# A change to a kernel

A Trainium2 kernel in raw Bass. Each change is traced through the code before it is run; then its result is given, and at the end why.

## The inputs

From the reference program:

~~~python
D_MODEL = 1024
BATCH = 1
SEQ = 256
DEPTH = 2
N_MIXERS = 2
D_FF = 4 * D_MODEL
RMS_EPS = 1e-6
NEG_INF = -1e30
GDN_HEADS = D_MODEL // 128
GDN_DK = 128
GDN_DV = 128
GDN_CONV = 5
GDN_CHUNK = 64
GDN_QKV = GDN_HEADS * (2 * GDN_DK + GDN_DV)
GDN_IN = GDN_QKV + GDN_HEADS * GDN_DV + 4 * GDN_HEADS
DSWA_CONFIGS = ((128, 1), (512, 4), (2048, 16))
DSWA_HEADS_PER_GROUP = 6
DSWA_HEAD_DIM = 64
DSWA_HEADS = len(DSWA_CONFIGS) * DSWA_HEADS_PER_GROUP
DSWA_WIDTH = DSWA_HEADS * DSWA_HEAD_DIM
REL_BUCKETS = 32
REL_MAX_DIST = 1024
N_LAYERS_A = (DEPTH + 1) // 2
N_LAYERS_B = DEPTH // 2
N_HEADS_MLA = 8
QK_NOPE = 64
QK_ROPE = 32
V_HEAD = 64
Q_RANK = 384
KV_RANK = 256
ROPE_THETA = 10000.0
Q_BLOCK = 128
MLA_WIDTH = N_HEADS_MLA * V_HEAD
POOL_WINDOWS = (2, 4, 8, 16)
POOL_GROUPS = 4
POOL_GROUP = 128
POOL_WIDTH = POOL_GROUPS * POOL_GROUP
POOL_OUT_GROUP = D_MODEL // POOL_GROUPS
CONV_HEADS = 8
CONV_HEAD_DIM = 64
CONV_WIDTH = CONV_HEADS * CONV_HEAD_DIM
CONV_K = 3
def setup_inputs(seed=0):
    out = dict(first_inputs(seed))
    for name, value in second_inputs(seed + 1).items():
        if name != "x":
            out[name + "_2"] = value
    return out
def setup_inputs(seed=0):
    import zlib
    import numpy as np
    out = dict(_drawn_inputs(seed))
    spreads = {}
    factors = {'rel_bias': 5.699,
     'gdn_norm_w': 3.651,
     'b_mod_2': 3.316,
     'b_gate_2': 8.0,
     'q_norm_g_2': 8.0,
     'w_uq_2': 2.718,
     'kv_norm_g_2': 8.0,
     'pool_scale_2': 5.067,
     'norm2_g_2': 3.663}
    for name, (base, spread) in spreads.items():
        noise = np.random.default_rng([zlib.crc32(name.encode()), seed]).standard_normal(out[name].shape)
        drawn = base * np.exp(spread * noise) if base else spread * noise
        out[name] = __import__('jax').numpy.asarray(drawn.astype(out[name].dtype))
    for name, factor in factors.items():
        out[name] = (out[name] * factor).astype(out[name].dtype)
    return out
~~~

## The kernel

This version passes the check below. Parts that the changes do not touch are left out, as marked.

~~~python
from contextlib import ExitStack
import math
import numpy as np
import concourse.bass as bass
from concourse import mybir
ALU = mybir.AluOpType
ACT = mybir.ActivationFunctionType
F32 = mybir.dt.float32
F32R = mybir.dt.float32r
I32 = mybir.dt.int32
U32 = mybir.dt.uint32
U8 = mybir.dt.uint8
AX = mybir.AxisListType.X
P = 128
D = 1024
KC = D // P
T = 256
TT = T // P
# ... lines 19 to 34 left out
NE, CAP, FF = 16, 32, 1024
# ... lines 36 to 49 left out
PM_AT = {"b_mod_2": 0, "norm1_g_2": 96, "norm2_g_2": 112}
CREDITED = ("s4_mm", "expert_done", "he_ready", "ys_out")
RING = 6
# ... lines 53 to 60 left out
SEC_UNITS = 18 + 6 * NE
# ... lines 62 to 73 left out
MOD_UNITS = ([U_MLP[0] + 5 + 3 * j for j in range(6)] + [U_SIN + at for at in S_MOD]
# ... lines 75 to 121 left out
def program(nc, A, out, stop=None):
    with ExitStack() as ctx:
        sb = lambda n, s, d=F32: ctx.enter_context(nc.sbuf_tensor(n, s, d))
        sems = {}
        def sem(n):
            if n not in sems:
                sems[n] = ctx.enter_context(nc.semaphore(n))
            return sems[n]
# ... lines 130 to 136 left out
        X = sb("x_resid", [P, TT, D])
        XN, XN_R = both("x_normed", [P, TT, D])
# ... lines 139 to 146 left out
        ar, ar_r = both("arena", [P, 20480])
# ... lines 148 to 153 left out
        freq, tokid = base[:, 2 * P:2 * P + 16], base[:, 2 * P + 16:2 * P + 18]
        class Carve:
            def __init__(self, at=0):
                self.at = at
            def __call__(self, *shape, parts=P):
                n = int(np.prod(shape))
                v = ar[0:parts, self.at:self.at + n]
                self.at += n
                assert self.at <= 20480, self.at
# ... lines 163 to 169 left out
        def bank(b, n=512):
            return PS[:, b, 0:n]
# ... lines 172 to 177 left out
        Z = c(TT, D)
# ... lines 179 to 184 left out
        GC = c(2, 2, 8)
        EG = c(2, 2, 8)
        KD_S = c(2, 2, 8)
        TOT = c(2, 2, 8)
        RQK = c(TT, 16)
        RQV = c(TT, 16)
        DTB = c(16); ALOG = c(16)
        SPT = c(6, 32)
        top = c.at
        CP = c(3, 260)
        CV = c(3, T)
        OA = Carve(top)
        O_ACC = OA(TT, GH, P)
        GJ = OA.at
        lanes = []
        for _ in range(2):
            lanes.append(dict(DT=OA(4, P), KD=OA(4, 2, P), Tm=OA(4, P), U=OA(4, P)))
        SST = OA(4, P)
        VN = OA(4, P)
        R1 = OA(4, P)
        c = Carve(0)
        HALF = SLOT // 2
        WH = [ar_r[:, x * HALF:(x + 1) * HALF] for x in range(4)]
        HTH_R = ar_r[:, 4 * HALF:5 * HALF].rearrange("p (a b) -> p a b", b=T)
        c.at = 14336
        RL = [c(TT, 512), c(TT, 512)]
        MT_R = ar_r[:, c.at:c.at + 1024].rearrange("p (a b) -> p a b", b=T)
        MT = c(4, T)
        MTH_R = ar_r[:, c.at:c.at + 1024].rearrange("p (a b) -> p a b", b=T)
        c(4, T)
        MA = [c(1024), c(1024)]
        c.at = 10240
        FGR = c(1024)
        c = Carve(0)
        SQKT = c(18, T)
        SV = c(TT, SH * SE)
        SP_ = c(2, TT, 512)
        SPT2 = c(2, 2, 512)
        NMX = c(2, TT); MX = c(2, TT); SM = c(2, TT)
        c.at = 11264
        RV = c(NREL); RMK = c(NREL); ROH = c(NREL); RTB = c(SH)
        SOT = c(9, T)
        c.at = 16384
        TZ = c(2, TT, 512)
        assert c.at <= 18432
        c = Carve(0)
        POOLM = c(TT, 4, T)
        WPOOL = c(4, T)
# ... lines 233 to 238 stand in the diff
        KRR = c(TT, ROPE)
        CQT = c(5, T)
        turned_at = c.at
        MQ = c(TT, MH, DQK)
        MK = c(TT, MH, DQK)
        assert c.at == turned_at + 3072
        MV = c(TT, MH, VH)
        RT = c(4, P)
        PU = c(TT, 512)
        MIXT = c(4, T)
        BCT = c(4, T)
        OT = c(4, T)
        MSM = c(MH, 2); MNM = c(MH, 2); SS2 = c(4); VAR2 = c(4); RS2 = c(4)
        q_at = c.at
        QT = c(MH, T)
        KT = c(MH, T)
        c = Carve(sec_top)
        MP = c(2, T); MP2 = c(2, T)
        c2 = Carve(c.at)
        MPT = [CQT[:, 0:2, :], CQT[:, 2:4, :]]
        c = Carve(q_at)
        CX = c(4, T)
        CZ = c(4, 258)
        c = Carve(turned_at)
        MG = c(KC, T)
        SG = c(2, T)
# ... lines 265 to 270 stand in the diff
        RM = c(TT); RSM = c(TT); RIN = c(TT)
        AT = c(T); AT2 = c(T)
        VALS = c(CAP); IDXF = c(CAP)
        BD = c(2, NE * CAP)
        XGE = c(KC, CAP)
        SREP = c(TT, 4, CAP)
        S4 = c(T)
        SILG = c(T)
        HE = c(T)
        HTE = c(2, P)
        YS = c(2, 512)
        zero1 = sb("zero", [P, 1])[:]
        GCOL = sb("gate_cols", [P, 16])[:]
        SCL = sb("norm_scale", [P, KC])[:]
        BIA = sb("norm_shift", [P, KC])[:]
        LC = sb("layer_cols", [P, 49])[:]
        PSC, BG, CW, QKG = LC[:, 0:8], LC[:, 8:32], LC[:, 32:44], LC[:, 44:49]
        IDXU = sb("topk_index", [16, CAP], U32)
        POSI = sb("pos_i", [P, TT], I32)
        nlev_ = len(LEVELS)
        small_at = lambda l, i: XN[:, 0, (l * 4 + i) * P:(l * 4 + i + 1) * P].rearrange("p (h c) -> p h c", c=Q32)
        small = [dict(AN=small_at(l, 0), Tm=small_at(l, 1), U=small_at(l, 2), PP=small_at(l, 3)) for l in range(2)]
        quads = [slice(Q32 * b, Q32 * (b + 1)) for b in range(4)]
        ajunk = sb("act_junk", [P, 1])
        eps = sb("eps", [P, 1])
        JUNK = lanes[0]["DT"][:, 0]
        GJUNK = ar[:, GJ:GJ + 1024].rearrange("p (t h e) -> p t h e", t=TT, e=P)
        YA = XN[:, 1, :].rearrange("p (t n) -> p t n", t=TT)
        YB = XN[:, 0, :].rearrange("p (t n) -> p t n", t=TT)
        MSTAGE = ar[:, GJ + 512:GJ + 512 + NMASK]
        w_full = [sem(f"w_full{i}") for i in range(RING)]
        w_free = [sem(f"w_free{i}") for i in range(RING)]
        def full(eng, n, turns=0):
            eng.wait_ge(w_full[n % RING], (turns + (n // RING + 1)) * 16)
        def colof(name, i):
            return COLS[:, COL[name] + i:COL[name] + i + 1]
        block = ctx.enter_context(nc.Block())
        FGR2 = GR
        @block.sync
        def _(sp):
            def load(n, src, turns=0, parts=P):
                if n >= RING:
                    sp.wait_ge(w_free[n % RING], turns + n // RING)
                a, b = src.shape[1], src.shape[2]
                dst = ring[n % RING][0:parts, 0:a * b].rearrange("p (a b) -> p a b", b=b)
                sp.dma_start(dst, src).then_inc(w_full[n % RING], 16)
            def dump(n):
                sp.wait_ge(sem("x_ready"), n)
# ... lines 319 to 323 left out
            for n, group in enumerate(ROWS):
                at = 0
                for name, cnt in group:
# ... lines 327 to 329 left out
                    sp.dma_start(XN[at:at + cnt, 1, n * P:(n + 1) * P],
                                 flat.rearrange("(r w) -> r w", w=P)).then_inc(sem("params_in"), 16)
                    at += cnt
            sp.dma_start(X[:], A["x"][0].rearrange("(t p) d -> p t d", p=P)).then_inc(sem("x_in"), 16)
            load(0, cols(A["gdn_w_in"][0], 0, 512))
            for name, width in (("b_mod_2", 96), ("norm1_g_2", 16), ("norm2_g_2", 16)):
                at = PM_AT[name]
                sp.dma_start(PMC[:, at:at + width].rearrange("p (m k) -> p m k", k=KC),
# ... lines 338 to 375 left out
            for at in range(24):
                if at in S_MOD:
                    mod(6 + S_MOD.index(at))
                    continue
                u = S_AT.index(at)
# ... lines 381 to 388 left out
            with sp.Fori(0, NL) as L:
# ... lines 390 to 411 left out
                with sp.Fori(0, NE) as e:
# ... lines 413 to 435 left out
        def _(pe):
            mm = nc.tensor.matmul
            def by_rows(t):
                return XN[:, t, :].rearrange("p (q k) -> p k q", k=KC)
            def used(ins, n):
                ins.then_inc(w_free[n % RING], 1)
            def norm(k, pm=False):
                pe.wait_ge(sem("xn0"), k + 1)
                for t in range(TT):
                    if t == 1:
                        pe.wait_ge(sem("xn1"), k + 1)
                    for dc in range(KC):
                        o = pair(4 + dc // 2, P)[:, (dc % 2) * 2 + t]
                        ins = nc.tensor.transpose(o, by_rows(t)[:, dc] if pm else XN[:, t, dc * P:(dc + 1) * P], ident)
# ... lines 450 to 452 left out
            def norm_split(k, t):
                pe.wait_ge(sem(f"xn{t}"), k + 1)
                for dc in range(KC):
                    ins = nc.tensor.transpose(PS[:, 4 + 2 * t + dc // 4, (dc % 4) * P:(dc % 4 + 1) * P],
                                              XN[:, t, dc * P:(dc + 1) * P], ident)
# ... lines 458 to 467 left out
            for n, group in enumerate(ROWS):
                cnt = sum(x for _, x in group)
                ins = nc.tensor.transpose(PS[:, 3, n * P:n * P + cnt], XN[0:cnt, 1, n * P:(n + 1) * P], ident[0:cnt, 0:cnt])
# ... lines 471 to 473 left out
            def qkv(ch):
# ... lines 475 to 479 left out
                for k in range(KC):
                    ins = mm(bank(ch % 4, T), W(n, 512)[:, k, (ch % 4) * P:(ch % 4 + 1) * P], HT[:, k, :],
# ... lines 482 to 503 left out
            def gate_step(it, k):
# ... lines 505 to 507 left out
                ins = mm(bank(3), HT[:, k, t * P:(t + 1) * P], W(U_Z + u, 512)[:, k, :],
# ... lines 509 to 647 left out
            for b in range(4):
# ... lines 649 to 653 left out
                for kk in range(4):
                    ins = mm(bank(b), Z[:, t, kk * P:(kk + 1) * P], W(U_GOUT, D)[:, kk, h * 512:(h + 1) * 512],
# ... lines 656 to 663 left out
            def rows_product(n, turns, lhs, first, last):
# ... lines 665 to 667 left out
                for kk, b in order:
                    t, h = b // 2, b % 2
                    ins = mm(bank(b), lhs[:, kk, t * P:(t + 1) * P], W(n, D)[:, kk, h * 512:(h + 1) * 512],
# ... lines 671 to 677 left out
            def mlp(l, k_norm):
# ... lines 679 to 686 left out
                def up(u, t, b):
# ... lines 688 to 691 left out
                    for hf in range(2):
                        wh, wl = parts(i, hf)
                        for kk in range(4):
# ... lines 695 to 698 left out
                            ins = three(bank(b), HTH_R[:, k, ts], HT_R[:, k, ts], wh[:, c], wl[:, c], k == 0, k == KC - 1)
# ... lines 700 to 705 left out
                def down(u, first, last, m=None):
# ... lines 707 to 713 left out
                    for b, k in order:
                        t, h = b // 2, b % 2
                        if halves_[k // 2] is None:
                            halves_[1] = parts(i, 1)
                        wh, wl = halves_[k // 2]
                        c = slice((k % 2) * D + h * 512, (k % 2) * D + (h + 1) * 512)
                        ts = slice(t * P, (t + 1) * P)
                        ins = three(bank(b), MTH_R[:, k, ts], MT_R[:, k, ts], wh[:, c], wl[:, c], first and k == 0, last and k == 3)
# ... lines 722 to 725 left out
                        if (b, k) == (3, 1) and m is not None:
# ... lines 727 to 764 left out
            def chunk(n):
# ... lines 766 to 770 left out
                for k in range(KC):
                    ins = mm(bank(n % 4, T), W(u, SCOLS)[:, k, (n % 3) * P:(n % 3 + 1) * P], HT[:, k, :],
# ... lines 773 to 777 left out
            def values(g, t):
# ... lines 779 to 785 left out
                for k in range(KC):
                    ins = mm(bank(t, SCOLS), HT[:, k, :].rearrange("p (m s) -> p s m", s=2)[:, t], W(n, SCOLS)[:, k, :],
# ... lines 788 to 834 left out
            def out_steps(i, a, z):
# ... lines 836 to 840 left out
                for b, kk in order[a:z]:
                    t, h = b // 2, b % 2
                    ins = mm(bank(b), SOT[:, 3 * kk + i, t * P:(t + 1) * P], W(n, D)[:, kk, h * 512:(h + 1) * 512],
# ... lines 844 to 894 left out
            with pe.Fori(0, NL) as L:
# ... lines 896 to 899 left out
                def tok(n, w, b):
                    full(pe, u2 + n, tu)
                    for t in range(TT):
                        for k in range(KC):
                            ins = mm(bank(b + t, w), HT[:, k, t * P:(t + 1) * P], W(u2 + n, w)[:, k, :],
# ... lines 905 to 942 left out
                for t in range(TT):
                    for h in range(2):
                        for k in range(3):
                            ins = mm(bank(4 + 2 * t + h, 384), CQT[:, k, t * P:(t + 1) * P], W(u2 + V_UQ, 768)[:, k, h * 384:(h + 1) * 384],
# ... lines 947 to 950 left out
                for t in range(TT):
                    for h in range(2):
                        for k in range(2):
                            ins = mm(bank(2 * t + h), CQT[:, 3 + k, t * P:(t + 1) * P], W(u2 + V_UKV, D)[:, k, h * 512:(h + 1) * 512],
# ... lines 955 to 970 left out
                def gate(s):
# ... lines 972 to 980 left out
                    else:
# ... lines 982 to 984 left out
                        for k in range(4):
                            ins = mm(o[:, 1], W(wu, D)[:, k, dc * P:(dc + 1) * P], (OT, BCT)[b // 2][:, k, :],
# ... lines 987 to 1011 left out
                        for t in range(TT):
                            for kt in range(TT):
                                ins = nc.tensor.transpose(pair(2 + g % 2, T)[:, kt, t * P:(t + 1) * P],
                                                          (MP, MP2)[g % 2][:, t, kt * P:(kt + 1) * P], ident)
                        ins.then_inc(sem("p_turned"), 1)
                    if h < MH - 1:
                        gate(2 * h + 1)
                    if h >= 2:
                        g = h - 2
                        pe.wait_ge(sem("pt_out"), L * 8 + g + 1 + NTRI)
                        lo = 64 * (g % 2)
                        for kt in range(TT):
                            ins = mm(pair(4 + g // 4, T)[lo:lo + 64, (g // 2) % 2], MV[:, kt, g, :], MPT[g % 2][:, kt, :],
                                     start=kt == 0, stop=kt == 1, skip_group_check=True)
                        if g % 4 == 3:
                            ins.then_inc(sem("m_pv"), 1)
                gate(15)
                pe.wait_ge(sem("ot_out"), L * 2 + 2)
                for s in range(16, 24):
                    gate(s)
                def spread(ins_col, b, name):
                    for dc in range(KC):
                        ins = mm(pair(b + dc // 4, P)[:, dc % 4], GCOL[:, ins_col + dc:ins_col + dc + 1].to_broadcast([P, P]), ident,
                                 start=True, stop=True, skip_group_check=True)
                    ins.then_inc(sem("spread"), 1)
                pe.wait_ge(sem("gcol"), L + 1)
                spread(0, 4, "g1")
                pe.wait_ge(sem("merge"), L * 24 + 24)
                for u in range(2):
                    rows_product(u2 + V_OUT + u, tu, MG[:, 4 * u:4 * u + 4, :], u == 0, u == 1)
                norm(L * 2 + 5, True)
                normed(L * 2 + 7)
                for t in range(TT):
                    for k in range(KC):
                        ins = mm(PS[:, 4, t * NE:(t + 1) * NE], HT[:, k, t * P:(t + 1) * P], WR[:, k, :], start=k == 0, stop=k == KC - 1)
                ins.then_inc(sem("router_mm"), 1)
                spread(8, 2, "g2")
                pe.wait_ge(sem("aff_ready"), L + 1)
                for t in range(TT):
                    ins = nc.tensor.transpose(PS[0:NE, 5, t * P:(t + 1) * P], AFF[:, t, :], ident)
                ins.then_inc(sem("aff_turned"), 1)
                pe.wait_ge(sem("bd_ready"), L + 1)
                for j in range(2):
                    ins = mm(bank(6 + j), ones[0:NE, :], BD[0:NE, j, :], start=True, stop=True)
                ins.then_inc(sem("picks_mm"), 1)
                pe.wait_ge(sem("st_ready"), L + 1)
                pe.wait_ge(sem("gr_out"), L * 2 + 2)
                for dc in range(KC):
# ... lines 1060 to 1066 stand in the diff
                pe.wait_ge(sem("filled"), 1)
                for b in range(4):
                    mm(bank(b), zero1.to_broadcast([P, P]), zero1.to_broadcast([P, 512]), start=True, stop=False, skip_group_check=True)
                with pe.Fori(0, NE) as e:
                    te = tu + e
                    v = u2 + V_MOE
                    ev = L * NE + e
                    pe.wait_ge(sem("xge_ready"), ev + 1)
                    pe.wait_ge(sem("ys_out"), ev * 2 + 1)
                    for m in range(2):
                        if m == 1:
                            pe.wait_ge(sem("he_ready"), ev + 1)
                        for u in range(2):
                            full(pe, v + 2 * m + u, te)
                            for kk in range(4):
                                for j in range(4):
                                    ins = mm(PS[32 * j:32 * j + 32, 4 + m, 0:T], XGE[:, 4 * u + kk, :],
                                             W(v + 2 * m + u, D)[:, kk, j * T:(j + 1) * T],
                                             start=u == 0 and kk == 0, stop=u == 1 and kk == 3, tile_position=(0, 32 * j),
                                             skip_group_check=True)
                            used(ins, v + 2 * m + u)
                    pe.wait_ge(sem("srep_ready"), ev + 1)
                    for t in range(TT):
                        ins = nc.tensor.transpose(PS[:, 6, T + t * P:T + (t + 1) * P], SREP[:, t].rearrange("p a b -> p (a b)"), ident)
                    ins.then_inc(sem("s4_mm"), 1)
                    pe.wait_ge(sem("s4_out"), ev + 1)
                    pe.wait_ge(sem("he_ready"), ev + 1 + 1)
                    for cc in range(2):
                        ins = nc.tensor.transpose(PS[:, 6, cc * P:(cc + 1) * P], HE.rearrange("p (q r) -> p r q", r=2)[:, cc], ident)
                    ins.then_inc(sem("hte_mm"), 1)
                    pe.wait_ge(sem("hte_out"), ev + 1)
                    for u in range(2):
                        full(pe, v + 4 + u, te)
                        for half in range(2):
                            for j in range(4):
                                k = 4 * u + j
                                ins = mm(PS[32 * j:32 * j + 32, (7, 4)[half], :], HTE[:, k % 2, 32 * (k // 2):32 * (k // 2) + 32],
                                         W(v + 4 + u, D)[:, j, half * 512:(half + 1) * 512],
                                         start=u == 0, stop=u == 1, tile_position=(0, 32 * j), skip_group_check=True)
                            if u == 1 and half == 0:
                                ins.then_inc(sem("y_half"), 1)
                        used(ins, v + 4 + u)
                    for u in range(2):
                        pe.wait_ge(sem("ys_out"), ev * 2 + u + 1 + 1)
                        for t in range(TT):
                            ins = mm(bank(2 * t + u), S4[:, t * P:(t + 1) * P], YS[:, u, :], start=False, stop=False, skip_group_check=True)
                    ins.then_inc(sem("expert_done"), 1)
        @block.vector
        def _(dve):
# ... lines 1116 to 1121 left out
            def mean_square(r, meanwhile=None):
                v.tensor_tensor_reduce(out=XN[:, 1, :], in0=X[:, 1, :], in1=X[:, 1, :], scale=1.0, scalar=0.0,
                                       op0=ALU.mult, op1=ALU.add, accum_out=ssq[:, 1:2])
                settle()
                v.tensor_scalar(var[:, 1:2], ssq[:, 1:2], 1.0 / D, EPS, ALU.mult, ALU.add).then_inc(sem("var1"), 1)
# ... lines 1127 to 1129 left out
            def norm(r, j, scale, shift=None, meanwhile=None):
                mean_square(r, meanwhile)
                v.tensor_scalar(XN[:, 1, :], X[:, 1, :], rstd[:, 1:2], None, ALU.mult).then_inc(sem("xn1"), 1)
                dve.wait_ge(sem("ht_psum"), j + 1)
                for dc in range(4, KC):
                    src = pair(4 + dc // 2, T)[:, dc % 2]
                    if shift is None:
# ... lines 1137 to 1140 left out
            def split_rest(s, t, scale):
                for dc in range(KC):
# ... lines 1143 to 1145 left out
                    v.scalar_tensor_tensor(HT_R[:, dc, ts], PS[:, 4 + 2 * t + dc // 4, (dc % 4) * P:(dc % 4 + 1) * P], scale(dc),
                                           HTH_R[:, dc, ts].bitcast(F32), ALU.mult, ALU.subtract).then_inc(sem("ht_ready"), 1)
            def norm_split(r, s, scale):
                mean_square(r, lambda: split_rest(s, 0, scale))
                v.tensor_scalar(XN[:, 1, :], X[:, 1, :], rstd[:, 1:2], None, ALU.mult).then_inc(sem("xn1"), 1)
                split_rest(s, 1, scale)
            def residual(n, complete):
                dve.wait_ge(sem("half_mm"), n)
                for b in range(4):
# ... lines 1155 to 1159 left out
                    ins = v.tensor_tensor(xs, bank(b), xs, ALU.add)
                ins.then_inc(sem("x_ready"), 1)
            def low(l, i):
                for hf in range(2):
                    h, slot, at = 2 * i + hf, mlp_unit(l, i) % RING, slice(hf * HALF, (hf + 1) * HALF)
                    dve.wait_ge(sem("hi"), 32 * l + h + 1)
                    v.tensor_tensor(ring_r[slot][:, at], ring[slot][:, at], WH[h % 4].bitcast(F32),
                                    ALU.subtract).then_inc(sem("w_lo"), 1)
# ... lines 1168 to 1230 left out
            v.tensor_scalar(KRD, KRD, BIG, None, ALU.subtract)
# ... lines 1232 to 1268 left out
            v.tensor_tensor(flat(KD_S), PS[:, 7, 32:64], flat(GC), ALU.subtract).then_inc(sem("decay_in"), 1)
# ... lines 1270 to 1299 left out
            for it in range(4):
# ... lines 1301 to 1311 left out
                for l in range(2):
                    dve.wait_ge(sem("core_setup"), 4 * it + l + 1)
                    for h in range(4):
                        ins = v.scalar_tensor_tensor(lanes[l]["DT"][:, h], pair(4 * l, P)[:, h], GC[:, d, l, hg + h:hg + h + 1],
                                                     NEGM[:, d, :], ALU.subtract, ALU.add)
# ... lines 1317 to 1379 left out
                v.tensor_tensor(R1, V[:, hs, snd, :], R1, ALU.subtract)
# ... lines 1381 to 1403 left out
            def mlp(l):
                def hidden_low(u):
                    dve.wait_ge(sem("act_hi"), NU * l + u + 1)
                    v.tensor_tensor(MT_R, MT, MTH_R.bitcast(F32), ALU.subtract).then_inc(sem("act_lo"), 1)
# ... lines 1408 to 1431 left out
            def values(g, t):
# ... lines 1433 to 1436 left out
                v.tensor_copy(SV[:, t, g * SCOLS:(g + 1) * SCOLS], bank(t, SCOLS)).then_inc(sem("tok_out"), 1)
            def biased(j):
# ... lines 1439 to 1442 left out
                for t in range(TT):
                    v.tensor_tensor_reduce(out=SP_[:, j % 2, t, :], in0=bank(6 + t), in1=TZ[:, j % 2, t, :], scale=1.0, scalar=-3e38,
# ... lines 1445 to 1506 left out
            def rotate(x1, x2, t, shape):
                cs, sn = COS[:, t, :], SIN[:, t, :]
                r = [RT[:, i, 0:16] if shape is None else RT[:, i, :].rearrange("p (h e) -> p h e", e=16) for i in range(4)]
                if shape is not None:
# ... lines 1511 to 1516 left out
                v.tensor_tensor(x1, r[0], r[1], ALU.subtract)
# ... lines 1518 to 1520 left out
            def gated_residual(n, tile1_ready):
                dve.wait_ge(sem("gr_out"), n)
                for b in range(4):
                    t, h = b // 2, b % 2
                    xs = X[:, t, h * 512:(h + 1) * 512]
                    v.tensor_tensor(TMP, bank(b), GR[:, h * 512:(h + 1) * 512], ALU.mult)
# ... lines 1527 to 1535 left out
            with dve.Fori(0, NL) as L:
# ... lines 1537 to 1554 left out
                for t in range(TT):
# ... lines 1556 to 1559 left out
                    v.tensor_copy(CQ[:, t, 0:QR], bank(t, QR)).then_inc(sem("cq_out"), 1)
                for t in range(TT):
# ... lines 1562 to 1565 left out
                    v.tensor_copy(CQ[:, t, QR:QKW], bank(2 + t, KVR)).then_inc(sem("cq_out"), 1)
# ... lines 1567 to 1596 left out
                dve.wait_ge(sem("mq_raw"), L + 1)
                for t in range(TT):
                    rotate(MQ[:, t, :, NOPE:NOPE + 16], MQ[:, t, :, NOPE + 16:DQK], t, MH)
                v.tensor_copy(RT[:, 0, 0:1], MQ[:, 0, 0, NOPE:NOPE + 1]).then_inc(sem("mq_ready"), 1)
                spent(dve, u2 + V_UKV, tu)
                for b in range(4):
                    t, h = b // 2, b % 2
                    v.tensor_copy(MK[:, t, 4 * h:4 * h + 4, 0:NOPE], pair(b, P)[:, :, 0:NOPE]).then_inc(sem("mk_ready"), 1)
                for g in range(8):
                    if g % 2 == 1:
                        dve.wait_ge(sem("mqk_mm"), L * 8 + g + 1)
                        dst, b = (QT, 4 + g) if g < 4 else (KT, g - 4)
                        gg = g % 4
                        v.tensor_copy(dst[0:DQK, 2 * gg:2 * gg + 2, :], pair(b, T)[0:DQK]).then_inc(sem("mqk_out"), 1)
                def merge(s):
                    b, dc = BRANCHES[s // 8], s % 8
                    dve.wait_ge(sem("gate_out"), L * 24 + s + 1)
                    y, sg, mg, MTMP = pair(6 + s % 2, T)[:, 1], SG[:, s % 2, :], MG[:, dc, :], MT2[:, s % 2, :]
                    if b == 1:
                        v.scalar_tensor_tensor(mg, y, PSC[:, dc:dc + 1], sg, ALU.mult, ALU.mult).then_inc(sem("merge"), 1)
                    else:
                        v.tensor_tensor(MTMP, y, sg, ALU.mult)
                        settle()
                        v.tensor_tensor(mg, mg, MTMP, ALU.add).then_inc(sem("merge"), 1)
                for h in range(MH + 1):
                    if h < MH:
                        dve.wait_ge(sem("scores_mm"), L * 8 + h + 1 + NTRI)
                        v.tensor_reduce(MNM[:, h, :], pair(h % 2, T), AX, ALU.max, negate=True).then_inc(sem("row_max"), 1)
                    if h >= 1:
                        g = h - 1
                        dve.wait_ge(sem("exp_done"), L * 16 + 2 * g + 2 + 2 * NTRI)
                        v.reciprocal(MSM[:, g, :], MSM[:, g, :])
                        settle()
                        for t in range(TT):
                            pt = (MP, MP2)[g % 2][:, t, :]
                            ins = v.tensor_scalar(pt, pt, MSM[:, g, t:t + 1], None, ALU.mult)
                        ins.then_inc(sem("m_p"), 1)
                    if h < MH:
                        merge(2 * h)
                        if h < MH - 1:
                            merge(2 * h + 1)
                dve.wait_ge(sem("m_pv"), L * 2 + 2)
                v.tensor_copy(OT[:, 2:4, :], pair(5, T)).then_inc(sem("ot_out"), 1)
                for s in range(15, 24):
                    merge(s)
                dve.wait_ge(sem("half_mm"), L + 5)
                gated_residual(L * 2 + 1, lambda: (settle(), spent(dve, u2 + V_OUT + 1, tu)))
                v.scalar_tensor_tensor(SCL, mc(4), 1.0, PMC[:, bass.ds(L * 8 + PM_AT["norm2_g_2"], 8)], ALU.add, ALU.mult)
# ... lines 1645 to 1650 stand in the diff
                v.reciprocal(RIN, RSM)
                settle()
                for t in range(TT):
                    ins = v.tensor_scalar(AFF[:, t, :], AFF[:, t, :], RIN[:, t:t + 1], None, ALU.mult)
                ins.then_inc(sem("aff_ready"), 1)
                dve.wait_ge(sem("aff_turned"), L + 1)
                v.tensor_copy(AT[0:NE, :], PS[0:NE, 5, 0:T])
                cur, other = AT[0:NE, :], AT2[0:NE, :]
                for r in range(CAP // 8):
                    settle()
                    best = VALS[0:NE, 8 * r:8 * r + 8]
                    v.max(best, cur)
                    settle()
                    v.max_index(IDXU[:, 8 * r:8 * r + 8], best, cur)
                    v.match_replace(other, best, cur, -1.0)
                    cur, other = other, cur
                settle()
                v.tensor_copy(IDXF[0:NE, :], IDXU[:])
                settle()
                eye16 = ident[0:NE, 0:NE].unsqueeze(2).to_broadcast([NE, NE, CAP])
                for j, src in enumerate((IDXF, VALS)):
                    ins = v.tensor_tensor(BD[0:NE, j, :].rearrange("p (e s) -> p e s", s=CAP), bm(src[0:NE, :], NE), eye16, ALU.mult)
# ... lines 1673 to 1679 stand in the diff
                    v.tensor_tensor(STV[:, t, :], bank(7), ST[:, t, :], ALU.mult)
                for dc in range(1, KC, 2):
                    dve.wait_ge(sem("xg_mm"), L * 8 + dc + 1)
                    v.tensor_scalar(XG[:, dc, :], bank(dc % 4), SCL[:, dc:dc + 1], BIA[:, dc:dc + 1],
                                    ALU.mult, ALU.add).then_inc(sem("xg_out1"), 1)
                settle()
                with dve.Fori(0, NE) as e:
                    te = tu + e
                    w = u2 + V_MOE
                    ev = L * NE + e
                    dve.wait_ge(w_free[(w + 3) % RING], te + (w + 3) // RING)
                    dve.wait_ge(sem("xg_out0"), L * 4 + 4)
                    v.tensor_copy(XGE, XG[:, :, bass.ds(e * CAP, CAP)]).then_inc(sem("xge_ready"), 1)
                    dve.wait_ge(sem("s4_mm"), ev + 1)
                    for t in range(TT):
                        ins = v.tensor_copy(SREP[:, t], STV[:, t, bass.ds(e * CAP, CAP)].unsqueeze(1).to_broadcast([P, 4, CAP]))
                    ins.then_inc(sem("srep_ready"), 1)
                    dve.wait_ge(sem("silg"), ev + 1)
                    spent(dve, w + 3, te)
                    v.tensor_tensor(HE, bank(5, T), SILG, ALU.mult).then_inc(sem("he_ready"), 1)
                    dve.wait_ge(sem("expert_done"), ev + 1)
                    for u in range(2):
                        if u == 0:
                            dve.wait_ge(sem("y_half"), ev + 1)
                        else:
                            spent(dve, w + 5, te)
                        v.tensor_copy(YS[:, u, :], bank((7, 4)[u])).then_inc(sem("ys_out"), 1)
                dve.wait_ge(sem("expert_done"), L * NE + NE + 1)
                gated_residual(L * 2 + 2, settle)
            mean_square(9)
            dve.wait_ge(sem("fgr_in"), 32)
            for t in range(TT):
                v.scalar_tensor_tensor(X[:, t, :], X[:, t, :], rstd[:, t:t + 1], FGR2, ALU.mult, ALU.mult).then_inc(sem("x_ready"), 1)
        @block.scalar
        def _(act):
            a = nc.scalar
            settle = a.drain
            def mean_square(r, x_count):
                if x_count is not None:
                    act.wait_ge(sem("x_half"), x_count)
                a.activation(XN[:, 0, :], X[:, 0, :], ACT.Square, accum_out=ssq[:, 0:1])
                settle()
                a.activation(var[:, 0:1], ssq[:, 0:1], ACT.Identity, scale=1.0 / D, bias=eps[:]).then_inc(sem("var0"), 1)
            def norm_split(r, s, x_count, scale):
                mean_square(r, x_count)
                act.wait_ge(sem("rstd_ready"), r * 2 + 1)
                a.activation(XN[:, 0, :], X[:, 0, :], ACT.Copy, scale=rstd[:, 0:1]).then_inc(sem("xn0"), 1)
                for t in range(TT):
                    act.wait_ge(sem("ht_psum"), 3 * s + t + 2)
                    for dc in range(KC):
                        a.activation(HTH_R[:, dc, t * P:(t + 1) * P], PS[:, 4 + 2 * t + dc // 4, (dc % 4) * P:(dc % 4 + 1) * P],
                                     ACT.Copy, scale=scale(dc)).then_inc(sem("h_hi"), 1)
            def norm(r, j, x_count, scale, shift=None):
                mean_square(r, x_count)
                act.wait_ge(sem("rstd_ready"), r * 2 + 1)
                a.activation(XN[:, 0, :], X[:, 0, :], ACT.Copy, scale=rstd[:, 0:1]).then_inc(sem("xn0"), 1)
                act.wait_ge(sem("ht_psum"), j + 1)
                for dc in range(4):
                    src = pair(4 + dc // 2, T)[:, dc % 2]
                    a.activation(HT[:, dc, :], src, ACT.Identity, scale=scale(dc),
                                 bias=0.0 if shift is None else shift(dc)).then_inc(sem("ht_ready"), 1)
            def high(l, i):
                full(act, mlp_unit(l, i))
                for hf in range(2):
# ... lines 1744 to 1748 left out
                    a.copy(WH[h % 4], ring[mlp_unit(l, i) % RING][:, hf * HALF:(hf + 1) * HALF]).then_inc(sem("hi"), 1)
            act.wait_ge(sem("cols_psum"), 1)
            for n, group in enumerate(ROWS):
                cnt = sum(x for _, x in group)
                a.copy(COLS[:, n * P:n * P + cnt], PS[:, 3, n * P:n * P + cnt]).then_inc(sem("cols_ready"), 1)
# ... lines 1754 to 1758 left out
            def conv_in(ch):
# ... lines 1760 to 1762 left out
                a.copy(CP[:, ch % 3, 2:2 + T], bank(ch % 4, T)).then_inc(sem("chunk_out"), 1)
# ... lines 1764 to 1767 left out
            def squares(ch):
# ... lines 1769 to 1776 left out
                a.copy(ajunk[:], RQK[:, 1, ch:ch + 1]).then_inc(sem("sq_done"), 1)
# ... lines 1778 to 1792 left out
            for g in range(4):
                act.wait_ge(sem("knt_mm"), g + 1)
                a.copy(KQT[:, 2 * g:2 * g + 2, 0, :], pair(4 + g % 2, T)).then_inc(sem("knt_done"), 1)
# ... lines 1796 to 1798 left out
            for it in range(4):
# ... lines 1800 to 1802 left out
                for q in range(NSMALL):
                    for l in range(2):
                        act.wait_ge(sem("p_mm"), (it * nlev_ + q) * 2 + l + 1)
                        a.copy(small[l]["PP"].rearrange("p h c -> p (h c)"), PS[:, 4 * l, 0:P]).then_inc(sem("p_out"), 1)
# ... lines 1807 to 1811 left out
                for l in range(2):
                    act.wait_ge(sem("u_grown"), (it * nlev_ + NSMALL - 1) * 2 + l + 1)
                    for r in quads:
                        a.copy(lanes[l]["U"][r, :, r], small[l]["U"][r])
                for l in range(2):
                    act.wait_ge(sem("p_mm"), (it * nlev_ + NSMALL) * 2 + l + 1)
                    a.copy(lanes[l]["DT"], pair(4 * l, P)).then_inc(sem("p_out"), 1)
                for l in range(2):
                    act.wait_ge(sem("t_turned"), 2 * it + l + 1)
                    a.copy(lanes[l]["U"], pair(4 * l + 2, P)).then_inc(sem("u_grown"), 1)
                for l in range(2):
                    act.wait_ge(sem("p_mm"), (it * nlev_ + NSMALL + 1) * 2 + l + 1)
                    a.copy(lanes[l]["DT"], pair(4 * l, P)).then_inc(sem("p_out"), 1)
                for i in range(2):
                    act.wait_ge(sem("tail_mm"), 6 * it + (1, 5)[i])
                    a.copy(VN, pair(6, P)).then_inc(sem("vn_out"), 1)
                    if i == 0:
                        act.wait_ge(sem("tail_mm"), 6 * it + 2)
                        a.copy(SST, pair(7, P)).then_inc(sem("s_out"), 1)
                        if it == 3:
                            act.wait_ge(sem("y_turned"), 1)
                            for t2 in range(TT):
                                a.copy(Z[:, t2, 0:512], bank(4 + t2)).then_inc(sem("y_back"), 1)
# ... lines 1835 to 1839 left out
                a.copy(Z[:, t, u * 512:(u + 1) * 512], bank(3)).then_inc(sem("z_act"), 1)
# ... lines 1841 to 1848 left out
            a.copy(HT[:, 4:8, 0:P], pair(4, P)).then_inc(sem("y_back"), 1)
# ... lines 1850 to 1853 left out
            def mlp(l):
                def relu(u, t):
# ... lines 1856 to 1861 left out
                    a.activation(RL[u % 2][:, t, :], bank(u if u < 2 and t == 0 else 4 + u if u < 2 else 4 + t),
                                 ACT.Relu).then_inc(sem("relu"), 1)
                def square(u):
# ... lines 1865 to 1868 left out
                    a.copy(MTH_R, MT).then_inc(sem("act_hi"), 1)
# ... lines 1870 to 1898 left out
            def chunk(n):
# ... lines 1900 to 1903 left out
                src = bank(n % 4, T)
# ... lines 1905 to 1908 left out
                else:
                    ins = a.copy(dst, src.rearrange("p (m s) -> p s m", s=TT))
# ... lines 1911 to 1918 left out
            def turned_p(j):
                act.wait_ge(sem("p_turned"), j + 1)
                a.copy(SPT2[:, j % 2, 0, :], bank(6))
                a.copy(SPT2[:, j % 2, 1, :], bank(7)).then_inc(sem("pt_out"), 1)
            def heads_out(i):
                act.wait_ge(sem("s_pv"), i + 1)
                for b, w in ((4, 2), (5, 1)):
                    o = bank(b)
# ... lines 1927 to 1929 left out
                    a.copy(dst, back).then_inc(sem("s_o_out"), 1)
# ... lines 1931 to 1958 left out
            with act.Fori(0, NL) as L:
# ... lines 1960 to 1967 left out
                a.copy(ajunk[:], SS2[:, 3:4]).then_inc(sem("sq2"), 1)
                for t in range(TT):
# ... lines 1970 to 1973 left out
                    ins = a.copy(PU[:, t, :], bank(4 + t))
                ins.then_inc(sem("pu_out"), 1)
                spent(act, u2 + V_CX, tu)
                for b in range(2):
                    ins = a.copy(CX[:, 2 * b:2 * b + 2, :], pair(6 + b, T))
# ... lines 1979 to 1981 left out
                    a.activation(CQT[:, cc, :], pair(4 + cc // 2, T)[:, cc % 2], ACT.Copy, scale=QKG[:, cc:cc + 1]).then_inc(sem("cqt_out"), 1)
                for j in range(2):
                    act.wait_ge(sem("mix_mm"), L * 2 + j + 1)
                    a.copy(MIXT[:, 2 * j:2 * j + 2, :], pair(7, T)).then_inc(sem("mix_out"), 1)
                spent(act, u2 + V_UQ, tu)
                for b in range(4):
                    t, h = b // 2, b % 2
                    ins = a.activation(MQ[:, t, 4 * h:4 * h + 4, :].rearrange("p a b -> p (a b)"), bank(4 + b, 384), ACT.Copy, scale=DQK ** -0.5)
                ins.then_inc(sem("mq_raw"), 1)
                for b in range(4):
                    t, h = b // 2, b % 2
                    act.wait_ge(sem("mk_ready"), L * 4 + b + 1)
                    ins = a.copy(MV[:, t, 4 * h:4 * h + 4, :], pair(b, P)[:, :, NOPE:P])
                ins.then_inc(sem("mv_out"), 1)
                for g in range(0, 8, 2):
                    act.wait_ge(sem("mqk_mm"), L * 8 + g + 1)
                    dst, b = (QT, 4 + g) if g < 4 else (KT, g - 4)
                    gg = g % 4
                    a.copy(dst[0:DQK, 2 * gg:2 * gg + 2, :], pair(b, T)[0:DQK]).then_inc(sem("mqk_out"), 1)
                def sigmoid(s):
                    if s % 4 == 3:
                        spent(act, u2 + V_GL[s // 4], tu)
                    else:
                        act.wait_ge(sem("gate_mm"), L * 18 + 3 * (s // 4) + s % 4 + 1)
                    if s >= 2:
                        act.wait_ge(sem("merge"), L * 24 + s - 1)
                    q = 8 * BRANCHES[s // 8] + s % 8
                    a.activation(SG[:, s % 2, :], pair(6 + s % 2, T)[:, 0], ACT.Sigmoid, bias=BG[:, q:q + 1]).then_inc(sem("gate_out"), 1)
                for h in range(MH + 1):
                    if h < MH:
                        act.wait_ge(sem("row_max"), L * 8 + h + 1 + NTRI)
                        if h >= 2:
                            act.wait_ge(sem("p_turned"), L * 8 + h - 1 + NTRI)
                        for t in range(TT):
                            a.activation((MP, MP2)[h % 2][:, t, :], pair(h % 2, T)[:, t], ACT.Exp, bias=MNM[:, h, t:t + 1],
                                         accum_out=MSM[:, h, t:t + 1]).then_inc(sem("exp_done"), 1)
                        sigmoid(2 * h)
                    if h >= 1:
                        g = h - 1
                        act.wait_ge(sem("p_turned"), L * 8 + g + 1 + NTRI)
                        a.copy(MPT[g % 2], pair(2 + g % 2, T)).then_inc(sem("pt_out"), 1)
                    if h < MH - 1:
                        sigmoid(2 * h + 1)
                act.wait_ge(sem("m_pv"), L * 2 + 1)
                a.copy(OT[:, 0:2, :], pair(4, T)).then_inc(sem("ot_out"), 1)
                for s in range(15, 24):
                    sigmoid(s)
# ... lines 2029 to 2034 stand in the diff
                    settle()
                a.copy(ajunk[:], RSM[:, 1:2]).then_inc(sem("aff_exp"), 1)
                act.wait_ge(sem("spread"), L * 2 + 2)
                a.copy(GR.rearrange("p (q k) -> p k q", k=KC), PS[:, 2:4, :].rearrange("p a (k q) -> p (a k) q", q=P)).then_inc(sem("gr_out"), 1)
                for dc in range(0, KC, 2):
                    act.wait_ge(sem("xg_mm"), L * 8 + dc + 1)
                    a.activation(XG[:, dc, :], bank(dc % 4), ACT.Identity, scale=SCL[:, dc:dc + 1], bias=BIA[:, dc:dc + 1]).then_inc(sem("xg_out0"), 1)
                with act.Fori(0, NE) as e:
                    te = tu + e
                    w = u2 + V_MOE
                    ev = L * NE + e
                    spent(act, w + 1, te)
                    act.wait_ge(sem("he_ready"), ev + 1)
                    a.activation(SILG, bank(4, T), ACT.Silu).then_inc(sem("silg"), 1)
                    act.wait_ge(sem("s4_mm"), ev + 1 + 1)
                    act.wait_ge(sem("expert_done"), ev + 1)
                    a.copy(S4, PS[:, 6, T:2 * T]).then_inc(sem("s4_out"), 1)
                    act.wait_ge(sem("hte_mm"), ev + 1)
                    a.copy(HTE, pair(6, P)[:, 0:2]).then_inc(sem("hte_out"), 1)
            mean_square(9, 9)
        @block.gpsimd
        def _(pool):
            g = nc.gpsimd
            for name in CREDITED:
                g.sem_inc(sem(name), 1)
            g.memset(zero1, 0.0)
            g.memset(CP[:, :, 0:2], 0.0)
            g.memset(nhalf[:], -0.5)
            g.memset(eps[:], EPS)
            g.memset(CP[:, :, 258:260], 0.0).then_inc(sem("filled"), 1)
            g.drain()
            def rsqrt(out, x, n):
                return g.tensor_tensor(out, x, nhalf[:, 0:n], ALU.pow)
            def norm(r):
                for t in range(TT):
                    pool.wait_ge(sem(f"var{t}"), r + 1)
                    rsqrt(rstd[:, t:t + 1], var[:, t:t + 1], 1).then_inc(sem("rstd_ready"), 1)
            norm(0)
            pool.wait_ge(sem("gdn_ms"), 1)
            rsqrt(RQV.rearrange("p a b -> p (a b)"), RQK.rearrange("p a b -> p (a b)"), 32).then_inc(sem("gdn_rs"), 1)
            for it in range(4):
                if it == 0:
                    pool.wait_ge(sem("decay_in"), 1 + 1)
                else:
                    pool.wait_ge(sem("core_done"), it)
                for l in range(2):
                    g.memset(lanes[l]["Tm"], 0.0)
# ... lines 2082 to 2107 left out
def kernel(**inputs):
# ... lines 2109 to 2115 left out
    out = nc.dram_tensor("out_x", (1, T, D), F32, kind="ExternalOutput").ap()
# ... lines 2117 to 2119 left out
~~~

## The check

Each version is built for the chip and then run in the instruction-level simulator with its race detector on. The run must end, and the outputs must be finite and agree with the reference within bounds. A version can fail by a data race, a semaphore race, a deadlock, NaN or inf, wrong values, a read of memory that it has not written, or a refusal by the build. The simulator fills memory that was never written with NaN and refuses most reads of bytes that still belong to an earlier tile.

## Change 1, to the kernel above

~~~diff
--- before.py
+++ after.py
@@ -233,6 +233,7 @@
         WR = c(KC, NE)
         GR = c(D)
         TMP = c(512)
+        XNH_R = ar_r[:, 0:TT * D].rearrange("p (t d) -> p t d", t=TT)
         sec_top = c.at
         CQ = c(TT, QKW)
         KR = c(TT, ROPE)
@@ -265,6 +266,7 @@
         MT2 = c(2, T)
         c = Carve(sec_top)
         XG = c(KC, NE * CAP)
+        ST_R = ar_r[:, c.at:c.at + TT * NE * CAP].rearrange("p (t n) -> p t n", t=TT)
         ST = c(TT, NE * CAP)
         STV = c(TT, NE * CAP)
         AFF = c(TT, NE)
@@ -1060,7 +1062,9 @@
                     if dc >= 4:
                         pe.wait_ge(sem(f"xg_out{dc % 2}"), L * 4 + (dc - 4) // 2 + 1)
                     for t in range(TT):
-                        ins = mm(bank(dc % 4), by_rows(t)[:, dc], ST[:, t, :], start=t == 0, stop=t == 1)
+                        for part in (XNH_R, XN_R):
+                            ins = mm(bank(dc % 4), part[:, t, :].rearrange("p (q k) -> p k q", k=KC)[:, dc], ST_R[:, t, :],
+                                     start=t == 0 and part is XNH_R, stop=t == 1 and part is XN_R)
                     ins.then_inc(sem("xg_mm"), 1)
                 pe.wait_ge(sem("xg_out0"), L * 4 + 4)
                 pe.wait_ge(sem("xg_out1"), L * 4 + 4)
@@ -1645,6 +1649,8 @@
                 v.tensor_copy(BIA, mc(3))
                 settle()
                 norm(L * 2 + 6, L * 2 + 7, lambda dc: SCL[:, dc:dc + 1], lambda dc: BIA[:, dc:dc + 1])
+                dve.wait_ge(sem("xn_hi"), L + 1)
+                v.tensor_tensor(XN_R[:], XN[:], XNH_R.bitcast(F32), ALU.subtract)
                 dve.wait_ge(sem("router_mm"), L + 1)
                 v.tensor_reduce(RM, PS[:, 4, 0:TT * NE].rearrange("p (t e) -> p t e", e=NE), AX, ALU.max, negate=True).then_inc(sem("rm"), 1)
                 dve.wait_ge(sem("aff_exp"), L + 1)
@@ -1673,7 +1679,7 @@
                 ins.then_inc(sem("bd_ready"), 1)
                 dve.wait_ge(sem("picks_mm"), L + 1)
                 for t in range(TT):
-                    ins = v.tensor_scalar(ST[:, t, :], bank(6), tokid[:, t:t + 1], None, ALU.is_equal)
+                    ins = v.tensor_scalar(ST_R[:, t, :], bank(6), tokid[:, t:t + 1], None, ALU.is_equal)
                 ins.then_inc(sem("st_ready"), 1)
                 settle()
                 for t in range(TT):
@@ -2029,6 +2035,7 @@
                 act.wait_ge(sem("spread"), L * 2 + 1)
                 a.copy(GR.rearrange("p (q k) -> p k q", k=KC), PS[:, 4:6, :].rearrange("p a (k q) -> p (a k) q", q=P)).then_inc(sem("gr_out"), 1)
                 norm(L * 2 + 6, L * 2 + 7, L * 2 + 6, lambda dc: SCL[:, dc:dc + 1], lambda dc: BIA[:, dc:dc + 1])
+                a.copy(XNH_R, XN[:]).then_inc(sem("xn_hi"), 1)
                 act.wait_ge(sem("rm"), L + 1)
                 for t in range(TT):
                     a.activation(AFF[:, t, :], PS[:, 4, t * NE:(t + 1) * NE], ACT.Exp, bias=RM[:, t:t + 1], accum_out=RSM[:, t:t + 1])
~~~

### Trace

1. Hunks in order.
   - `XNH_R` is a float32r view of arena columns 0:2048.
   - `ST_R` is a float32r view of the columns that `ST` takes next.
   - The gather matmul becomes four float32r products per `dc`, into `bank(dc % 4)`.
   - DVE gains a wait on `xn_hi` and a subtract into `XN_R`.
   - The `is_equal` result is written through `ST_R`.
   - ACT gains a copy of `XN` into `XNH_R` that increments `xn_hi`.

2. Sizes. `TT * D` is 2·1024 = 2048. `ST_R` is captured at `c.at` just before `ST = c(TT, NE * CAP)`, so it covers the same 2·512 = 1024 columns. No carve grows, so space is unchanged. `STV` still reads `ST`, the same bytes, after the `settle()` that follows `st_ready`.

3. Is ACT's copy ordered behind both halves of `XN`? ACT writes half 0 and increments `xn0`; DVE writes half 1 and increments `xn1`. PE's `norm(L * 2 + 5, True)` waits on both before its transposes finish, and ACT's `norm` then waits `ht_psum` before the copy. That chain covers half 0, written on ACT itself, as well as half 1.

4. Does the in-place DVE subtract overtake a reader of `XN`? The PE transposes are covered by DVE's own `ht_psum` wait inside `norm`. ACT's copy is covered by `dve.wait_ge(sem("xn_hi"), L + 1)`. One increment per trip gives 1 at L=0 and 2 at L=1, and no later increment can come before DVE's progress in the next trip. The output range equals the input range element for element, with no shift between them.

5. Does PE see finished halves? PE waits `st_ready`, which DVE gives after the subtract and after many later completed operations with drains between. `XNH_R` was complete before `xn_hi` let DVE continue. Both are ordered transitively.

6. Cycle check. ACT's copy needs only `ht_psum`; it stands before the `rm` wait. DVE waits `xn_hi` before producing `rm`. `router_mm` needs only `HT`. Nothing turns back on itself.

7. Matmul trips. dc=0: (t0,hi) has start; (t0,lo) and (t1,hi) have neither flag; (t1,lo) has stop. dc=4 returns to bank 0 after the `xg_out0` wait; dc=7 uses bank 3 in the same way. The output is 512 fp32, one 2 KiB bank. Both operands are float32r, written through float32r views by ACT and DVE. The rearrangement keeps partition as dim 0 with a step of 8 elements, and gives 128 stationary columns.

8. Values. `ST` holds only 0 and 1, so each product selects hi or lo. hi + lo restores the normalized value up to the rounding of the small remainder. The table `HT` and the router do not read the altered `XN`. The pick order therefore stays as it was.

9. Later use of `XN`: the next norm rewrites half 0 on ACT after `x_half` and half 1 on DVE. Both lie behind the residual, which needs `expert_done` and thus the earlier PE gathers. The last printed reader of the remainder is the gather itself.

10. What lives in arena columns 0:2048? `c = Carve(0)` then `POOLM = c(TT, 4, T)` takes 2·4·256 = 2048, exactly these. `WPOOL` starts at 2048 and is untouched. Is `POOLM` needed again? `mean_square(9)` after norms 5 and 6 at L=0, and the 16-wide `norm2_g_2` at `L * 8`, give NL=2, so the second trip needs the pooling matrix. Within one trip its use precedes `mix_mm`, well before the copy.

11. Who fills `POOLM`, once or per trip? The filling lines and the top of the SP loop are left out. If it were filled once, trip L=1 would find normalized activations in place of the pooling matrix. If it is refilled by SP in each trip, the refill comes after SP's expert loads. The late ones wait on `w_free` from PE expert matmuls, issued and completed after the gathers, so the refill would not overtake the `XNH_R` readers. No printed line shows a single fill.

12. Weighing. Every printed access is ordered, and the float32r operands are written as such. The riskiest new access is ACT's write over `POOLM`. Against the current trip's pool product it is closed by the `ht_psum` wait; against the next trip it rests on an unseen refill. With no printed fault, the forecast is a pass, with wrong values in the second trip as the main alternative.

Verdict before the run: it passes the check (chance of passing: 60 in 100).

### Result

The version read memory that it had not written, or went out of bounds.

~~~text
RuntimeError: Attempt to read data for sbuf tensor arena (id: 32) accessed memory that's potentially conflicting with
  - arena_r (line 124, 
~~~

## Trying a fix

The message refuses a read made through `arena` (id 32) because its bytes belong to `arena_r`, named with line 124; the rest is cut. `ST_R` now receives the `is_equal` result, but `STV` still multiplies `bank(7)` by `ST`, the `arena` view of those 1024 columns. The changed output line set this off. `settle()` orders the accesses but does not change the view. The repair can read `ST_R.bitcast(F32)`, as other printed code reads `HTH_R`, and keep the write, because the gather needs the float32r write. The same slip would wait in trip two if a left-out line filled `POOLM` once: `XNH_R` covers `POOLM`, columns 0:2048. After `CZ`, columns 18228:20276 hold only `KT`, whose used rows are rewritten before each use, and lie above `YS`, which ends at 15078.

~~~diff
--- before.py
+++ after.py
@@ -234,5 +234,4 @@
         GR = c(D)
         TMP = c(512)
-        XNH_R = ar_r[:, 0:TT * D].rearrange("p (t d) -> p t d", t=TT)
         sec_top = c.at
         CQ = c(TT, QKW)
@@ -261,4 +260,5 @@
         CX = c(4, T)
         CZ = c(4, 258)
+        XNH_R = ar_r[:, c.at:c.at + TT * D].rearrange("p (t d) -> p t d", t=TT)
         c = Carve(turned_at)
         MG = c(KC, T)
@@ -1684,5 +1684,5 @@
                 settle()
                 for t in range(TT):
-                    v.tensor_tensor(STV[:, t, :], bank(7), ST[:, t, :], ALU.mult)
+                    v.tensor_tensor(STV[:, t, :], bank(7), ST_R[:, t, :].bitcast(F32), ALU.mult)
                 for dc in range(1, KC, 2):
                     dve.wait_ge(sem("xg_mm"), L * 8 + dc + 1)
~~~

`STV` reads through the view that wrote the bytes, and `POOLM` survives into the second trip. The copy into the old `KT` columns follows the scores through `ht_psum`; the next `KT` writes follow the gathers in PE order. The range ends at 20276, inside 20480, and no printed MoE carve reaches it. A left-out user of those columns is the remaining risk, which is modest, so a pass is likely. Chance of passing: 85 in 100.

The patched version passed the check.

The run confirms that the patched version passes, in the check and not on a chip. For `ST` the patch only quiets the check: same bytes, same order. It keeps the change's products. Moving `XNH_R` rests on a guess at the left-out filling of `POOLM`. "hold only `KT`" is false: `KT` ends at 20268, eight columns short, and earlier sections' `TZ` and `MA` reach there too.

## Why change 1 failed

The rule that decides the case is that the simulator refuses most reads of SBUF bytes that do not go through the tensor name under which those bytes were last written. It comes from the message and from the kernel's own habit, not from a skill page. Before the change, the `is_equal` write and the `STV` read both used `ST`, under one name. The message as printed does not name the reading line. The `STV` read is printed and comes in the first trip, before any read of `POOLM` in the second trip could meet `XNH_R`.

On a chip likely no harm (not run): an operand is a start address with steps, by the Trainium skill's SBUF page, so both names reach the same bytes. The values are only 0 and 1, and the `settle()` between writer and reader stands in both versions.

The trace in hindsight. Step 2 stopped short: its sentence is true, but it does not clear the read. It said "`STV` still reads `ST`, the same bytes, after the `settle()`", and took equal addresses plus order as enough. It did not ask under which name the bytes had been written.

The printed code showed the habit: fp32 reads of data written through a float32r view keep that name and add a bitcast, as in `HTH_R[:, dc, ts].bitcast(F32)`, `WH[h % 4].bitcast(F32)` and `MTH_R.bitcast(F32)`. The change does so itself in `XNH_R.bitcast(F32)`, and omits it only for `ST`.

Step 12 weighed order, but order was not the deciding property. Its "With no printed fault" was false: the write through `ST_R` and the read through `ST` are both printed. Steps 10 and 11 raised `POOLM` as a possible second fault. The patched version moves `XNH_R` away from it, so its pass does not show whether that overlap would have failed.

To carry over. When a change moves a write to a second tensor name over the same storage, list every later reader of those bytes and check that each reads through the writer's name, with a bitcast where the dtype differs; equal addresses and a drain do not satisfy this checker.
